# A change to a kernel

A Trainium2 kernel in raw Bass. Each change is traced through the code before it is run; then its result is given, and at the end why.

## The inputs

From the reference program:

~~~python
D_MODEL = 1024
BATCH = 1
SEQ = 256
DEPTH = 2
N_MIXERS = 2
N_RG_LAYERS = (DEPTH + 1) // 2
N_AT_LAYERS = DEPTH // 2
NORM_EPS = 1e-6
LRU_WIDTH = D_MODEL
LRU_N_BLOCKS = 4
LRU_BLOCK_W = LRU_WIDTH // LRU_N_BLOCKS
CONV_WIDTH = 4
LRU_C = 8.0
A_MIN, A_MAX = 0.9, 0.999
ATT_WIDTH = D_MODEL
N_HEADS = 8
HEAD_DIM = ATT_WIDTH // N_HEADS
ROT_DIM = HEAD_DIM // 4
ROPE_THETA = 500000.0
MOBA_BLOCK = 256
MOBA_TOPK = 3
Q_CHUNK = 16
kernel_name = "hybrid_rglru_moba_gated"
_drawn_inputs = setup_inputs
def setup_inputs(seed: int = 0) -> dict:
    key = jax.random.key(seed)
    ks = jax.random.split(key, 20)
    na, nb = N_RG_LAYERS, N_AT_LAYERS
    f32 = jnp.float32
    def nrm(k, shape, fan_in):
        return jax.random.normal(k, shape, f32) * (fan_in ** -0.5)
    a_c = jax.random.uniform(ks[9], (na, LRU_WIDTH), f32, A_MIN, A_MAX)
    a0 = a_c ** (1.0 / LRU_C)
    lam = jnp.log(a0) - jnp.log1p(-a0)
    return {
        "x": jax.random.normal(ks[0], (BATCH, SEQ, D_MODEL), f32),
        "rg_norm": 1.0 + 0.02 * jax.random.normal(ks[1], (na, D_MODEL), f32),
        "rg_w_in": nrm(ks[2], (na, D_MODEL, 2 * LRU_WIDTH), D_MODEL),
        "rg_conv_w": nrm(ks[3], (na, CONV_WIDTH, LRU_WIDTH), CONV_WIDTH),
        "rg_conv_b": 0.01 * jax.random.normal(ks[4], (na, LRU_WIDTH), f32),
        "rg_w_rgate": nrm(ks[5], (na, LRU_N_BLOCKS, LRU_BLOCK_W, LRU_BLOCK_W), LRU_BLOCK_W),
        "rg_b_rgate": 0.01 * jax.random.normal(ks[6], (na, LRU_N_BLOCKS, LRU_BLOCK_W), f32),
        "rg_w_igate": nrm(ks[7], (na, LRU_N_BLOCKS, LRU_BLOCK_W, LRU_BLOCK_W), LRU_BLOCK_W),
        "rg_b_igate": 0.01 * jax.random.normal(ks[8], (na, LRU_N_BLOCKS, LRU_BLOCK_W), f32),
        "rg_lambda": lam,
        "rg_w_out": nrm(ks[10], (na, LRU_WIDTH, D_MODEL), LRU_WIDTH),
        "at_norm": 1.0 + 0.02 * jax.random.normal(ks[11], (nb, D_MODEL), f32),
        "at_w_in": nrm(ks[12], (nb, D_MODEL, 4 * ATT_WIDTH), D_MODEL),
        "at_w_out": nrm(ks[13], (nb, ATT_WIDTH, D_MODEL), ATT_WIDTH),
        "final_norm": 1.0 + 0.02 * jax.random.normal(ks[14], (D_MODEL,), f32),
    }
def setup_inputs(seed=0):
    import zlib
    import numpy as np
    out = dict(_drawn_inputs(seed))
    spreads = {}
    factors = {'rg_norm': 6.063,
     'rg_b_rgate': 8.0,
     'rg_b_igate': 8.0,
     'at_norm': 8.0,
     'final_norm': 2.879}
    for name, (base, spread) in spreads.items():
        noise = np.random.default_rng([zlib.crc32(name.encode()), seed]).standard_normal(out[name].shape)
        drawn = base * np.exp(spread * noise) if base else spread * noise
        out[name] = __import__('jax').numpy.asarray(drawn.astype(out[name].dtype))
    for name, factor in factors.items():
        out[name] = (out[name] * factor).astype(out[name].dtype)
    return out
~~~

## The kernel

This version passes the check below. Parts that the changes do not touch are left out, as marked.

~~~python
from contextlib import ExitStack
import numpy as np
import concourse.bass as bass
from concourse import mybir
from concourse.alu_op_type import AluOpType as ALU
D = 1024
T = 256
P = 128
KT = D // P
WARM = 12
NPIECE = 4
TT = T // P
NR = 4
CW = D // NR
HT = CW // P
TAPS = 4
ROT = 32
HALF = ROT // 2
RTOP = 2 * ROT - HALF
EPS = 1e-6
SCALE = float(P) ** -0.5
NTERM = 8
NCONST = TAPS + 4
CHUNK = KT * CW
GCHUNK = HT * 2 * CW
S_XQ, S_GK, S_RV, S_OG, S_O2 = range(5)
NSLOT = 5
F32, F32R, BF16 = mybir.dt.float32, mybir.dt.float32r, mybir.dt.bfloat16
ACT = mybir.ActivationFunctionType
AX = mybir.AxisListType.X
def build(nc, x_t, w_xq, w_gk, w_ri, w_v, w_og, w_o2, consts, tables, out_t):
    ctx = ExitStack()
    with ctx:
        def sb(name, cols, dt=F32):
            return ctx.enter_context(nc.sbuf_tensor(name, [P, cols], dt))
        def sem(name):
            return ctx.enter_context(nc.semaphore(name))
        raw = [sb(f"raw{j}", CHUNK) for j in range(NSLOT)]
        whi = [sb(f"whi{j}", CHUNK, F32R) for j in range(NSLOT)]
        wlo = [sb(f"wlo{j}", CHUNK, F32R) for j in range(NSLOT)]
        xt = sb("xt", KT * T)
        hhi, hlo = sb("hhi", KT * T, F32R), sb("hlo", KT * T, F32R)
        sq = sb("sq", KT * T)
        cg = sb("cg", (NCONST + 3) * KT)
        tab = sb("tab", 2 * P + 2 * T)
        ones = sb("ones", P)
        ssum = sb("ssum", T)
        ssum2 = sb("ssum2", T)
        xn, gs = sb("xn", HT * T), sb("gs", HT * T)
        zeros = sb("zeros", 2 * T, BF16)
        warm = sb("warm", 1)
        eps, minus1 = sb("eps", 1), sb("minus1", NR * HT)
        half_b = sb("half_b", NR * HT * 2)
        lam = sb("lam", 6 * NR * HT)
        c4 = sb("c4", NR * HT * 2)
        rinv = sb("rinv", T)
        rtok = sb("rtok", 2 * TT)
        diag = sb("diag", T)
        con_v = sb("con_v", HT * NCONST)
# ... lines 60 to 67 left out
        yhi, ylo = sb("yhi", HT * T, F32R), sb("ylo", HT * T, F32R)
        rot = sb("rot", HT * T)
        vv = ix
        qT, kT = tr, ti
        pr = sb("pr", HT * 3 * P)
        pT = sb("pT", HT * 3 * P)
        mx, nb, rs, rc = (sb(n, HT * TT) for n in ("mx", "nb", "rs", "rc"))
        def psum(name):
            return ctx.enter_context(nc.psum_tensor(name, [P, 2 * T], F32))
        W = [psum(f"work{i}") for i in range(4)]
        A = [psum(f"acc{i}") for i in range(4)]
        def v3(t, n, m, at=0):
            return t[:, at:at + n * m].rearrange("p (n m) -> p n m", n=n)
        def f(t):
            return t.bitcast(F32)
        con, gn = cg[:, 0:NCONST * KT], cg[:, NCONST * KT:]
        idm, rp = tab[:, 0:2 * P], tab[:, 2 * P:]
        g_rg, g_at, g_fin = (gn[:, i * KT:(i + 1) * KT] for i in range(3))
        cos_t, sin_t = (rp[:, i * T:(i + 1) * T] for i in range(2))
        ident, mask = idm[:, 0:P], idm[:, P:2 * P]
        sums_before = (0, KT // 2 - 1, KT // 2 - 1 + KT - 1, KT - 2 + KT - 1)
        raw_in = [sem(f"raw_in{j}") for j in range(NSLOT)]
        x_in = [sem(f"x_in{c}") for c in range(NPIECE)]
        w0_in = [sem(f"w0_in{c}") for c in range(NPIECE)]
        xq_half_in = sem("xq_half_in")
        g0_in = [sem(f"g0_in{c}") for c in range(2)]
        hi_rdy = [sem(f"hi_rdy{j}") for j in range(NSLOT)]
        lo_rdy = [sem(f"lo_rdy{j}") for j in range(NSLOT)]
        used = [sem(f"used{j}") for j in range(NSLOT)]
        (c_in, i_in, piece_hi, piece_lo, diag_rdy, rb_done, rb_rdy, const_rdy, sq_rdy, ss_done, std_rdy, h_hi, h_lo, c4_rdy, ssum_step, gn_rdy, xn_rdy, lam_abs, lam_step, hb_rdy, e_lam,
         zero_done, con_v_rdy, cb_v_rdy, i_done, out_done, xc_init, conv_step, xchi_rdy,
         xclo_rdy, tr_rdy, ti_rdy, tg_rdy, a_rdy, a2_rdy, a2c_rdy, m_rdy, ix_rdy, u_rdy, scan_rdy, sg_rdy, y_rdy,
         yhi_rdy, ylo_rdy, x1_rdy, rtok_rdy, q_rdy, k_rdy, v_rdy, rope_step,
         qT_rdy, kT_rdy, s_done, masked, mx_rdy, nb_rdy, exp_rdy, rc_rdy, pr_rdy, pT_done, pT_a,
         pT_v, o_done, out_w, out_rdy, xg_rdy, ssum2_step, pool_out, pool_waited, tg1_rdy) = (sem(n) for n in (
             "c_in i_in piece_hi piece_lo diag_rdy rb_done rb_rdy const_rdy sq_rdy ss_done std_rdy h_hi h_lo c4_rdy ssum_step gn_rdy xn_rdy lam_abs lam_step hb_rdy e_lam "
             "zero_done con_v_rdy cb_v_rdy i_done out_done xc_init conv_step xchi_rdy "
             "xclo_rdy tr_rdy ti_rdy tg_rdy a_rdy a2_rdy a2c_rdy m_rdy ix_rdy u_rdy scan_rdy sg_rdy y_rdy "
             "yhi_rdy ylo_rdy x1_rdy rtok_rdy q_rdy k_rdy v_rdy rope_step "
             "qT_rdy kT_rdy s_done masked mx_rdy nb_rdy exp_rdy rc_rdy pr_rdy pT_done pT_a "
             "pT_v o_done out_w out_rdy xg_rdy ssum2_step pool_out pool_waited tg1_rdy").split())
        block = ctx.enter_context(nc.Block())
        @block.sync
        def _(sp):
            def load(j, n, dram, at, words=CHUNK, first=False):
                if not first:
                    sp.wait_ge(hi_rdy[j], n)
                    sp.wait_ge(lo_rdy[j], n)
                sp.dma_start(raw[j][:, 0:words],
                             dram[bass.ds(at, 1), :, :].rearrange("a p c -> p (a c)")).then_inc(raw_in[j], 16)
            def pieces_of(n, words):
                return [slice(c * words // n, (c + 1) * words // n) for c in range(n)]
            for c, (w, v) in enumerate(zip(pieces_of(NPIECE, KT * T), pieces_of(NPIECE, CHUNK))):
                sp.dma_start(xt[:, w], x_t[:, w]).then_inc(x_in[c], 16)
                sp.dma_start(raw[S_XQ][:, v], w_xq[0, :, v]).then_inc(w0_in[c], 16)
            for c, w in enumerate(pieces_of(2, CHUNK)):
                sp.dma_start(raw[S_GK][:, w], w_gk[0, :, w]).then_inc(g0_in[c], 16)
            sp.dma_start(tab[:, :], tables).then_inc(i_in, 16)
            sp.wait_ge(hi_rdy[S_XQ], 1)
            sp.wait_ge(lo_rdy[S_XQ], 1)
            for c, w in enumerate(pieces_of(2, CHUNK)):
                sp.dma_start(raw[S_XQ][:, w], w_xq[1, :, w]).then_inc(raw_in[S_XQ] if c else xq_half_in, 16)
                if c == 0:
                    load(S_RV, 0, w_ri, 0, GCHUNK, first=True)
            load(S_GK, 1, w_gk, 1)
            for c, w in enumerate(pieces_of(2, CHUNK)):
                sp.wait_ge(piece_lo, NPIECE + 3 + c)
                sp.dma_start(raw[S_XQ][:, w], w_xq[2, :, w]).then_inc(raw_in[S_XQ] if c else xq_half_in, 16)
            load(S_RV, 1, w_ri, 1, GCHUNK)
            load(S_OG, 0, w_og, 0, first=True)
            load(S_O2, 0, w_o2, 0, first=True)
            load(S_XQ, 3, w_xq, 3)
            load(S_GK, 2, w_gk, 2)
            load(S_RV, 2, w_ri, 2, GCHUNK)
            load(S_OG, 1, w_og, 1)
            for r in (2, 3):
                load(S_XQ, r + 2, w_xq, r + 2)
                load(S_RV, r + 1, *((w_ri, r + 1, GCHUNK) if r < NR - 1 else (w_v, 0)))
                load(S_GK, r + 1, w_gk, r + 1)
                load(S_OG, r, w_og, r)
            load(S_O2, 1, w_o2, 1)
            load(S_GK, NR + 1, w_gk, NR + 1)
            load(S_RV, NR + 1, w_v, 1)
            for r in range(1, NR):
                load(S_OG, NR + r - 1, w_og, NR + r - 1)
                if r > 1:
                    load(S_O2, r, w_o2, r)
                load(S_XQ, NR + 1 + r, w_xq, NR + 1 + r)
                if r < NR - 1:
                    load(S_GK, NR + 1 + r, w_gk, NR + 1 + r)
                    load(S_RV, NR + 1 + r, w_v, 1 + r)
            for c in range(4):
                sp.wait_ge(*((out_rdy, c + 1) if c < 3 else (pool_out, 1)))
                sp.dma_start(out_t[:, c * 2 * T:(c + 1) * 2 * T], sq[:, c * 2 * T:(c + 1) * 2 * T]).then_inc(out_w, 16)
            sp.wait_ge(out_w, 4 * 16)
        @block.gpsimd
        def _(pool):
            pool.memset(zeros[:, :], 0.0).then_inc(const_rdy, 1)
            pool.memset(ones[:, :], 1.0).then_inc(const_rdy, 1)
            pool.memset(eps[:, :], EPS).then_inc(const_rdy, 1)
            pool.memset(minus1[:, :], -1.0).then_inc(const_rdy, 1)
            pool.memset(rot[:, :], 0.0).then_inc(const_rdy, 1)
            ts, tt = pool.tensor_scalar, pool.tensor_tensor
            pool.wait_ge(c_in, 16)
            L8 = NR * HT
            con3 = v3(con, L8, NCONST)
            lam_in = con3[:, :, NCONST - 1]
            L = [lam[:, i * L8:(i + 1) * L8] for i in range(6)]
            steps = 0
            def chain(ins):
                nonlocal steps
                steps += 1
                ins.then_inc(lam_step, 1)
                pool.wait_ge(lam_step, steps)
            ts(v3(half_b, L8, 2), con3[:, :, TAPS + 1:TAPS + 3], 0.5, None, ALU.mult).then_inc(hb_rdy, 1)
            chain(ts(L[5], lam_in, 0.0, None, ALU.min))
            chain(ts(L[2], lam_in, 0.0, None, ALU.max))
            tt(L[0], L[5], L[2], ALU.subtract).then_inc(lam_abs, 1)
            def log_sigmoid():
                pool.wait_ge(e_lam, 1)
                e = L[1]
                chain(ts(L[2], e, 2.0, None, ALU.add))
# ... lines 190 to 199 left out
                c43 = v3(c4, L8, 2)
                ts(c43[:, :, 0], L[4], 4.0, None, ALU.mult).then_inc(c4_rdy, 1)
                ts(c43[:, :, 1], L[4], 8.0, None, ALU.mult).then_inc(c4_rdy, 1)
            def sum_tiles(n, tiles=KT):
                for k in range(1, tiles):
                    pool.wait_ge(sq_rdy, n * NPIECE + k // 2 + 1)
                    if k == 1 and n:
                        pool.wait_ge(ss_done, n)
                    if k > 1:
                        pool.wait_ge(ssum_step, sums_before[n] + k - 1)
                    a = sq[:, 0:T] if k == 1 else ssum[:, :]
                    tt(ssum[:, :], a, sq[:, k * T:(k + 1) * T], ALU.add).then_inc(ssum_step, 1)
            def waited():
                pool.sem_inc(pool_waited, 1)
            def conv_start(r):
                pool.wait_ge(con_v_rdy, r + 1)
                pool.wait_ge(xn_rdy, r + 1)
                waited()
                for m in range(HT):
                    c0 = m * NCONST
                    ts(xc[:, m * T:(m + 1) * T], xn[:, m * T:(m + 1) * T], con_v[:, c0 + TAPS - 1:c0 + TAPS],
                       con_v[:, c0 + TAPS:c0 + TAPS + 1], ALU.mult, ALU.add).then_inc(xc_init, 1)
            def split_lo(j, n, words=CHUNK):
                pool.wait_ge(hi_rdy[j], n + 1)
                tt(wlo[j][:, 0:words], raw[j][:, 0:words], f(whi[j])[:, 0:words], ALU.subtract).then_inc(lo_rdy[j], 1)
            def round1(r, first=False):
                pool.wait_ge(ix_rdy, r + 1)
                conv_start(r + 1)
                split_lo(S_RV, r + 1, GCHUNK)
                pool.wait_ge(tg_rdy, r + 1)
                waited()
                ts(tg[:, :], tg[:, :], 1.0, 1.0, ALU.mult, ALU.add).then_inc(tg1_rdy, 1)
                if not first:
                    pool.wait_ge(y_rdy, r)
                pool.wait_ge(tg1_rdy, r + 1)
                tt(sg[:, :], tg[:, :], gs[:, :], ALU.mult).then_inc(sg_rdy, 1)
            sum_tiles(0, KT // 2)
            log_sigmoid()
            pool.wait_ge(piece_hi, NPIECE + 4)
            pool.wait_ge(piece_lo, NPIECE + 3)
            w = slice(CHUNK // 2, CHUNK)
            tt(wlo[S_XQ][:, w], raw[S_XQ][:, w], f(whi[S_XQ])[:, w], ALU.subtract).then_inc(piece_lo, 1)
            pool.wait_ge(piece_lo, NPIECE + 4)
            pool.sem_inc(lo_rdy[S_XQ], 1)
            split_lo(S_GK, 1)
            round1(0, first=True)
            pool.wait_ge(raw_in[S_O2], 16)
            pool.tensor_copy(whi[S_O2][:, :], raw[S_O2][:, :]).then_inc(hi_rdy[S_O2], 1)
            with pool.Fori(1, NR - 1) as r:
                round1(r)
            split_lo(S_O2, 0)
            sum_tiles(1)
            split_lo(S_OG, NR - 1)
            split_lo(S_XQ, NR + 1)
            with pool.Fori(1, NR) as r:
                split_lo(S_OG, NR + r - 1)
            sum_tiles(2, KT // 2)
            pool.wait_ge(xg_rdy, NPIECE)
            pool.wait_ge(rb_rdy, 3)
            s = slice((NPIECE - 1) * 2 * T, NPIECE * 2 * T)
            tt(v3(sq, 2, T, s.start), v3(xt, 2, T, s.start),
               rinv[:, :].rearrange("p (a t) -> p a t", a=1).to_broadcast([P, 2, T]), ALU.mult).then_inc(pool_out, 1)
        @block.tensor
        def _(pe):
            def mm(o, w, x, start=False, stop=False):
                return pe.matmul(o, w, x, start=start, stop=stop, skip_group_check=True)
            def split3(o, ahi, alo, bhi, blo, start, stop):
                mm(o, ahi, bhi, start=start)
                mm(o, ahi, blo)
                return mm(o, alo, bhi, stop=stop)
            def chunk_ready(j, n):
                pe.wait_ge(hi_rdy[j], n + 1)
                pe.wait_ge(lo_rdy[j], n + 1)
            def project(j, n, bank, wait_h=0, between={}, pieces=None):
                if pieces is None:
                    chunk_ready(j, n)
                for k in range(KT):
                    if k in between:
                        between[k]()
                    if pieces and k % (KT // pieces[0]) == 0:
                        pe.wait_ge(piece_hi, pieces[1] + pieces[0] * k // KT + 1)
                        pe.wait_ge(piece_lo, pieces[1] + pieces[0] * k // KT + 1)
                    if wait_h:
                        pe.wait_ge(h_hi, (wait_h - 1) * KT + k + 1)
                        pe.wait_ge(h_lo, (wait_h - 1) * KT + k + 1)
                    for m in range(HT):
                        w = slice(k * CW + m * P, k * CW + m * P + P)
                        h = slice(k * T, (k + 1) * T)
                        last = split3(bank[:, m * T:(m + 1) * T], whi[j][:, w], wlo[j][:, w], hhi[:, h], hlo[:, h],
                                      k == 0 and m == 0, k == KT - 1)
                last.then_inc(used[j], 1)
            def project_tok(j, n, bank):
                chunk_ready(j, n)
                for k in range(KT):
                    for t in range(TT):
                        w = slice(k * CW, (k + 1) * CW)
                        h = slice(k * T + t * P, k * T + t * P + P)
                        last = split3(bank[:, t * CW:(t + 1) * CW], hhi[:, h], hlo[:, h], whi[j][:, w], wlo[j][:, w],
                                      k == 0 and t == 0, k == KT - 1)
                last.then_inc(used[j], 1)
            def clear_acc():
                for a in A:
                    last = mm(a[:, :], zeros[:, 0:P], zeros[:, :], start=True)
                last.then_inc(zero_done, 1)
            def project_out(j, n, yn, last_of_layer=False, y_hi=yhi, y_lo=ylo, between={}):
                chunk_ready(j, n)
                pe.wait_ge(yhi_rdy, yn + 1)
                pe.wait_ge(ylo_rdy, yn + 1)
                for c in range(KT):
                    if c in between:
                        between[c]()
                    for k in range(HT):
                        w = slice(k * D + c * P, k * D + c * P + P)
                        y = slice(k * T, (k + 1) * T)
                        last = split3(A[c // 2][:, (c % 2) * T:(c % 2 + 1) * T], whi[j][:, w], wlo[j][:, w],
                                      y_hi[:, y], y_lo[:, y], False, last_of_layer and k == HT - 1)
                    if last_of_layer and c % 2 == 1 and c < KT - 1:
                        last.then_inc(out_done, 1)
                last.then_inc(used[j], 1)
            def sum_squares(n, bank, parts):
                pe.wait_ge(ssum_step, sums_before[n + 1])
                if len(parts) > 1:
                    pe.wait_ge(ssum2_step, KT // 2 - 1)
                for a in parts:
                    for t in range(TT):
                        last = mm(bank[:, t:t + 1], a[:, t * P:(t + 1) * P], ones[:, 0:1],
                                  start=a is ssum and t == 0, stop=a is parts[-1])
                last.then_inc(ss_done, 1)
            def sum_last_squares():
                for k in (*range(KT // 2, KT - 2), None, KT - 2, KT - 1):
                    if k is None:
                        pe.wait_ge(ssum_step, sums_before[3])
                    elif k % 2 == 0:
                        pe.wait_ge(sq_rdy, 2 * NPIECE + k // 2 + 1)
                    for t in range(TT):
                        a, at = (ssum, 0) if k is None else (sq, k * T)
                        last = mm(W[1][:, t:t + 1], a[:, at + t * P:at + (t + 1) * P], ones[:, 0:1],
                                  start=k == KT // 2 and t == 0, stop=k == KT - 1)
                last.then_inc(ss_done, 1)
            def broadcast_rms(n, bank):
                pe.wait_ge(diag_rdy, n + 1)
                mm(bank[:, 0:T], ones[:, :], diag[:, :], start=True, stop=True).then_inc(rb_done, 1)
            pe.wait_ge(const_rdy, 1)
            for i in range(WARM):
                mm(W[3][:, :], zeros[:, 0:P], zeros[:, :], start=True, stop=True)
            def gates(r, first=False):
                chunk_ready(S_RV, r)
                pe.wait_ge(xchi_rdy, r + 1)
                pe.wait_ge(xclo_rdy, r + 1)
                if first:
                    pe.wait_ge(rb_rdy, 1)
                else:
                    pe.wait_ge(tr_rdy, r)
                    pe.wait_ge(ti_rdy, r)
                for g in (1, 0):
                    for m in range(HT):
                        for k in range(HT):
                            w = slice(k * 2 * CW + g * CW + m * P, k * 2 * CW + g * CW + m * P + P)
                            x = slice(k * T, (k + 1) * T)
                            last = split3(W[2 + g][:, m * T:(m + 1) * T], whi[S_RV][:, w], wlo[S_RV][:, w],
                                          xchi[:, x], xclo[:, x], m == 0 and k == 0, k == HT - 1)
                    last.then_inc(i_done if g else used[S_RV], 1)
            def next_branch(r):
                pe.wait_ge(xn_rdy, r)
                project(S_XQ, r, W[0])
            def this_gate(r):
                pe.wait_ge(gn_rdy, r)
                project(S_GK, r, W[1])
            project(S_XQ, 0, W[0], wait_h=1, pieces=(NPIECE, 0))
# ... lines 369 to 371 left out
            gates(0, first=True)
            pe.wait_ge(xn_rdy, 2)
            clear_acc()
            with pe.Fori(1, NR - 1) as r:
# ... lines 376 to 383 left out
            def pv(r):
                pe.wait_ge(pT_a, r + 1)
                pe.wait_ge(pT_v, r + 1)
                for h in range(HT):
                    mm(W[1][:, h * T:(h + 1) * T], vv[:, h * P:(h + 1) * P], pT[:, h * 3 * P:h * 3 * P + T], start=True)
                    last = mm(W[1][:, h * T + P:(h + 1) * T], vv[:, CW + h * P:CW + (h + 1) * P],
                              pT[:, h * 3 * P + T:(h + 1) * 3 * P], stop=True)
                last.then_inc(o_done, 1)
            def scores(r):
                pe.wait_ge(qT_rdy, r + 1)
                pe.wait_ge(kT_rdy, r + 1)
                pe.wait_ge(v_rdy, r + 1)
                for h, b in ((0, 3), (1, 0)):
                    mm(W[b][:, 0:P], qT[:, h * T:h * T + P], kT[:, h * T:h * T + P], start=True, stop=True)
                    mm(W[b][:, P:3 * P], qT[:, h * T + P:(h + 1) * T], kT[:, h * T:(h + 1) * T],
                       start=True, stop=True).then_inc(s_done, 1)
            def key(r):
                pe.wait_ge(gn_rdy, r + NR)
                project(S_GK, r + NR, W[2])
# ... lines 403 to 419 left out
            def next_query(r):
                pe.wait_ge(exp_rdy, 4 * r)
                project(S_XQ, r + NR, W[0])
# ... lines 423 to 445 left out
        def _(act):
            def split_hi(j, n, words=CHUNK, slot_free=False):
                act.wait_ge(raw_in[j], 16 * n if j in (S_XQ, S_GK) else 16 * n + 16)
                if not slot_free:
                    act.wait_ge(used[j], n)
                nc.scalar.activation(whi[j][:, 0:words], raw[j][:, 0:words], ACT.Copy).then_inc(hi_rdy[j], 1)
# ... lines 452 to 456 left out
            def h_high(k, gain):
                nc.scalar.activation(hhi[:, k * T:(k + 1) * T], xt[:, k * T:(k + 1) * T], ACT.Copy,
                                     scale=gain[:, k:k + 1]).then_inc(h_hi, 1)
            def squares(c):
                s = slice(c * KT * T // NPIECE, (c + 1) * KT * T // NPIECE)
                nc.scalar.activation(sq[:, s], xt[:, s], ACT.Square).then_inc(sq_rdy, 1)
            def piece_high(j, c, n):
                w = slice(c * CHUNK // n, (c + 1) * CHUNK // n)
                nc.scalar.activation(whi[j][:, w], raw[j][:, w], ACT.Copy).then_inc(piece_hi, 1)
            def whole_high(j, n):
                act.wait_ge(piece_hi, n)
                act.sem_inc(hi_rdy[j], 1)
# ... lines 469 to 486 left out
            def rms(n, bank):
                act.wait_ge(ss_done, n + 1)
                nc.scalar.activation(rtok[:, 0:TT], bank[:, 0:TT], ACT.Sqrt, bias=eps[:, :], scale=1.0 / D)\
                    .then_inc(std_rdy, 1)
            def keep_rms(n, bank):
                act.wait_ge(rb_done, n + 1)
                nc.scalar.activation(rinv[:, :], bank[:, 0:T], ACT.Copy).then_inc(rb_rdy, 1)
# ... lines 494 to 512 left out
            def round1(r, first=False, last=False):
                def gate_tanh():
                    act.wait_ge(gn_rdy, r + 1)
                    if not first:
                        act.wait_ge(sg_rdy, r)
                    nc.scalar.activation(tg[:, :], gs[:, :], ACT.Tanh, scale=0.5).then_inc(tg_rdy, 1)
# ... lines 519 to 530 left out
                if not last:
                    split_hi(S_RV, r + 1, GCHUNK)
                act.wait_ge(tr_rdy, r + 1)
                if not first:
                    act.wait_ge(scan_rdy, HT * r)
                    act.wait_ge(m_rdy, r)
                for i, (dst, rdy) in enumerate(((a2, a2_rdy), (av, a_rdy))):
                    for m in range(HT):
# ... lines 539 to 541 left out
                if not last:
                    gate_tanh()
                act.wait_ge(a2c_rdy, r + 1)
                if not first:
                    act.wait_ge(u_rdy, r)
                nc.scalar.activation(mv[:, :], a2[:, :], ACT.Sqrt, bias=1.0, scale=-1.0).then_inc(m_rdy, 1)
                if last:
                    gate_tanh()
# ... lines 550 to 560 left out
            for c in range(NPIECE):
                act.wait_ge(x1_rdy, c + 1)
                h_high(2 * c, g_at)
                h_high(2 * c + 1, g_at)
                squares(c)
            rms(1, W[1])
            split_hi(S_RV, NR)
            act.wait_ge(rtok_rdy, 2)
            def token_scaled(dst, bank, rdy):
                for t in range(TT):
                    ins = nc.scalar.activation(dst(t), bank[:, t * CW:(t + 1) * CW], ACT.Copy,
                                               scale=rtok[:, TT + t:TT + t + 1])
                ins.then_inc(rdy, 1)
            def round2(r, first=False, last=False):
# ... lines 575 to 581 left out
                if not first:
                    act.wait_ge(o_done, r)
                token_scaled(lambda t: vv[:, t * CW:(t + 1) * CW], W[3], v_rdy)
                split_hi(S_XQ, n + 1)
                for h, b in ((0, 3), (1, 0)):
                    act.wait_ge(nb_rdy, 2 * r + h + 1)
                    if not first:
                        act.wait_ge(pT_done, 2 * r)
                        act.wait_ge(rc_rdy, 2 * r)
                    for t in range(TT):
                        s = slice(0, P) if t == 0 else slice(P, 3 * P)
                        nc.scalar.activation(pr[:, h * 3 * P + s.start:h * 3 * P + s.stop], W[b][:, s], ACT.Exp,
                                             bias=nb[:, h * TT + t:h * TT + t + 1], scale=SCALE,
                                             accum_out=rs[:, h * TT + t:h * TT + t + 1]).then_inc(exp_rdy, 1)
                act.wait_ge(pT_done, 2 * r + 1)
                nc.scalar.activation(pT[:, 0:3 * P], W[1][:, 0:3 * P], ACT.Copy).then_inc(pT_a, 1)
                act.wait_ge(gn_rdy, n + 1)
                nc.scalar.activation(tg[:, :], gs[:, :], ACT.Tanh, scale=0.5).then_inc(tg_rdy, 1)
                if not last:
                    split_hi(S_GK, n + 1)
                    split_hi(S_RV, n + 1)
            round2(0, first=True)
            with act.Fori(1, NR - 1) as r:
                round2(r)
            round2(NR - 1, last=True)
            nc.scalar.activation(warm[:, :], eps[:, :], ACT.Sqrt)
            for c in range(NPIECE):
                act.wait_ge(x1_rdy, NPIECE + c + 1)
                squares(c)
            rms(2, W[1])
            keep_rms(2, W[1])
        @block.vector
        def _(dve):
            tt, stt, ts = nc.vector.tensor_tensor, nc.vector.scalar_tensor_tensor, nc.vector.tensor_scalar
            def split_lo(j, n, words=CHUNK):
                dve.wait_ge(hi_rdy[j], n + 1)
                tt(wlo[j][:, 0:words], raw[j][:, 0:words], f(whi[j])[:, 0:words], ALU.subtract)\
                    .then_inc(lo_rdy[j], 1)
            dve.wait_ge(c_in, 16)
            def h_low(k, gain, n):
                s = slice(k * T, (k + 1) * T)
                dve.wait_ge(h_hi, n * KT + k + 1)
                stt(hlo[:, s], xt[:, s], gain[:, k:k + 1], f(hhi)[:, s], ALU.mult, ALU.subtract).then_inc(h_lo, 1)
            def piece_low(j, c, n, count):
                w = slice(c * CHUNK // n, (c + 1) * CHUNK // n)
                dve.wait_ge(piece_hi, count)
                tt(wlo[j][:, w], raw[j][:, w], f(whi[j])[:, w], ALU.subtract).then_inc(piece_lo, 1)
            def whole_low(j, count):
                dve.wait_ge(piece_lo, count)
                dve.sem_inc(lo_rdy[j], 1)
            for c in range(NPIECE):
                h_low(2 * c, g_rg, 0)
# ... lines 634 to 639 left out
            def inverse_rms(n):
                dve.wait_ge(std_rdy, n + 1)
                if n:
                    dve.wait_ge(rb_done, n)
                nc.vector.reciprocal(rtok[:, TT:2 * TT], rtok[:, 0:TT]).then_inc(rtok_rdy, 1)
                dve.wait_ge(rtok_rdy, n + 1)
                for t in range(TT):
                    ins = ts(diag[:, t * P:(t + 1) * P], ident, rtok[:, TT + t:TT + t + 1], None, ALU.mult)
                ins.then_inc(diag_rdy, 1)
            for k in range(KT // 2 + 1, KT):
                i = k - KT // 2
                if i > 1:
                    dve.wait_ge(ssum2_step, i - 1)
                dve.wait_ge(sq_rdy, k // 2 + 1)
                a = sq[:, KT // 2 * T:(KT // 2 + 1) * T] if i == 1 else ssum2[:, :]
                tt(ssum2[:, :], a, sq[:, k * T:(k + 1) * T], ALU.add).then_inc(ssum2_step, 1)
            piece_low(S_XQ, 0, 2, NPIECE + 3)
            dve.wait_ge(i_in, 16)
            inverse_rms(0)
            split_lo(S_RV, 0, GCHUNK)
            def normalise(dst, bank):
                return tt(v3(dst, HT, T), v3(bank, HT, T),
                          rinv[:, :].rearrange("p (a t) -> p a t", a=1).to_broadcast([P, HT, T]), ALU.mult)
            def branch(r, bank):
                nc.vector.tensor_copy(con_v[:, :], v3(con, NR, HT * NCONST)[:, bass.ds(r, 1), :]
                                      .rearrange("p a c -> p (a c)")).then_inc(con_v_rdy, 1)
                dve.wait_ge(used[S_XQ], r + 1)
                normalise(xn, bank).then_inc(xn_rdy, 1)
            def gate(r):
                dve.wait_ge(used[S_GK], r + 1)
                normalise(gs, W[1]).then_inc(gn_rdy, 1)
            def conv(r):
                dve.wait_ge(con_v_rdy, r + 1)
                dve.wait_ge(xn_rdy, r + 1)
                for i in range(1, TAPS):
                    for m in range(HT):
                        dve.wait_ge(xc_init, HT * r + m + 1)
                        if i > 1:
                            dve.wait_ge(conv_step, 6 * r + (i - 2) * HT + m + 1)
                        c = m * NCONST + TAPS - 1 - i
                        o = xc[:, m * T + i:(m + 1) * T]
                        stt(o, xn[:, m * T:(m + 1) * T - i], con_v[:, c:c + 1], o, ALU.mult, ALU.add)\
                            .then_inc(conv_step, 1)
            def y_split(n, other):
                y_hi, y_lo = (xchi, xclo) if other else (yhi, ylo)
                dve.wait_ge(y_rdy, n + 1)
                nc.vector.tensor_copy(y_hi[:, :], yy[:, :]).then_inc(yhi_rdy, 1)
                dve.wait_ge(yhi_rdy, n + 1)
                tt(y_lo[:, :], yy[:, :], f(y_hi)[:, :], ALU.subtract).then_inc(ylo_rdy, 1)
            def gate_constants(r):
                for src, at in ((half_b, 0), (c4, HT * 2)):
                    nc.vector.tensor_copy(cb_v[:, at:at + HT * 2], v3(src, NR, HT * 2)[:, bass.ds(r, 1), :]
                                          .rearrange("p a c -> p (a c)")).then_inc(cb_v_rdy, 1)
            def conv_split(r):
                dve.wait_ge(conv_step, 6 * r + 6)
                nc.vector.tensor_copy(xchi[:, :], xc[:, :]).then_inc(xchi_rdy, 1)
                dve.wait_ge(xchi_rdy, r + 1)
                tt(xclo[:, :], xc[:, :], f(xchi)[:, :], ALU.subtract).then_inc(xclo_rdy, 1)
# ... lines 698 to 756 left out
            def residual(c, n):
                if c < 3:
                    dve.wait_ge(out_done, 3 * n + c + 1)
                else:
                    dve.wait_ge(*((used[S_XQ], 2 * NR + 1) if n else (used[S_O2], 1)))
                s = slice(c * 2 * T, (c + 1) * 2 * T)
                tt(xt[:, s], A[c][:, :], xt[:, s], ALU.add).then_inc(x1_rdy, 1)
            for c in range(5):
                if c < 4:
                    residual(c, 0)
                if c > 0:
                    for k in (2 * c - 2, 2 * c - 1):
                        dve.wait_ge(x1_rdy, c)
                        h_low(k, g_at, 1)
            inverse_rms(1)
            def silu_out(r, first=False, last=False):
                dve.wait_ge(o_done, r + 1)
                dve.wait_ge(sg_rdy, NR + r + 1)
                stt(yy[:, :], W[1][:, :], 0.5, sg[:, :], ALU.mult, ALU.mult).then_inc(y_rdy, 1)
                if not first and not last:
                    dve.wait_ge(used[S_O2], r + 1)
                y_split(NR + r, last)
            def on_heads(table, at, n):
                return table[at:at + n, :].rearrange("p (a t) -> p a t", a=1).to_broadcast([n, HT, T])
            def rotate(r, steps, slot, bank, dst, read, rdy):
# ... lines 782 to 784 left out
                def part(x, at, n):
                    return x[at:at + n, :].rearrange("p (a t) -> p a t", a=HT)
                for src, to in ((0, ROT), (ROT, 0)):
                    tt(part(rot, to, HALF), part(dst, src, HALF), on_heads(sin_t, src, HALF), ALU.mult)\
                        .then_inc(rope_step, 1)
                dve.wait_ge(rope_step, 6 * r + steps + 2)
                tt(part(dst, 0, RTOP), part(dst, 0, RTOP), on_heads(cos_t, 0, RTOP), ALU.mult).then_inc(rope_step, 1)
                dve.wait_ge(rope_step, 6 * r + steps + 3)
                tt(dst[0:RTOP, :], dst[0:RTOP, :], rot[0:RTOP, :], ALU.add).then_inc(rdy, 1)
            def round2(r, first=False, last=False):
                n = r + NR
                if first:
                    split_lo(S_RV, n)
                    dve.wait_ge(rb_rdy, 2)
                    dve.wait_ge(const_rdy, 5)
                rotate(r, 0, S_XQ, W[0], qT, q_rdy, qT_rdy)
                rotate(r, 3, S_GK, W[2], kT, k_rdy, kT_rdy)
                if not first:
                    split_lo(S_O2, r)
                for h, b in ((0, 3), (1, 0)):
                    dve.wait_ge(s_done, 2 * r + h + 1)
                    dia = W[b][:, :].rearrange("p (n m) -> p n m", n=2)[:, :, 0:P]
                    tt(dia, dia, mask.rearrange("p (a m) -> p a m", a=1).to_broadcast([P, 2, P]), ALU.add)\
                        .then_inc(masked, 1)
                    dve.wait_ge(masked, 2 * r + h + 1)
                    nc.vector.reduce_max(mx[:, h * TT:h * TT + 1], W[b][:, 0:P], AX).then_inc(mx_rdy, 1)
                    nc.vector.reduce_max(mx[:, h * TT + 1:h * TT + 2], W[b][:, P:3 * P], AX).then_inc(mx_rdy, 1)
                    dve.wait_ge(mx_rdy, 4 * r + 2 * h + 2)
                    ts(nb[:, h * TT:(h + 1) * TT], mx[:, h * TT:(h + 1) * TT], -SCALE, None, ALU.mult)\
                        .then_inc(nb_rdy, 1)
                for h in range(HT):
                    dve.wait_ge(exp_rdy, 4 * r + 2 * h + 2)
                    nc.vector.reciprocal(rc[:, h * TT:(h + 1) * TT], rs[:, h * TT:(h + 1) * TT]).then_inc(rc_rdy, 1)
                    dve.wait_ge(rc_rdy, 2 * r + h + 1)
                    for t in range(TT):
                        s = slice(h * 3 * P, h * 3 * P + P) if t == 0 else slice(h * 3 * P + P, (h + 1) * 3 * P)
                        ts(pr[:, s], pr[:, s], rc[:, h * TT + t:h * TT + t + 1], None, ALU.mult).then_inc(pr_rdy, 1)
                dve.wait_ge(used[S_OG], n)
                normalise(gs, W[2]).then_inc(gn_rdy, 1)
                dve.wait_ge(pT_done, 2 * r + 2)
                nc.vector.tensor_copy(pT[:, 3 * P:6 * P], W[3][:, 0:3 * P]).then_inc(pT_v, 1)
                if not first:
                    split_lo(S_XQ, n + 1)
                dve.wait_ge(tg_rdy, NR + r + 1)
                dve.wait_ge(gn_rdy, n + 1)
                stt(sg[:, :], tg[:, :], 1.0, gs[:, :], ALU.add, ALU.mult).then_inc(sg_rdy, 1)
                if not last:
                    split_lo(S_GK, n + 1)
                    split_lo(S_RV, n + 1)
                silu_out(r, first, last)
            round2(0, first=True)
            with dve.Fori(1, NR - 1) as r:
                round2(r)
            round2(NR - 1, last=True)
            for c in range(4):
                residual(c, 1)
            for c in range(NPIECE):
                dve.wait_ge(sq_rdy, 2 * NPIECE + c + 1)
                for k in (2 * c, 2 * c + 1):
                    ins = ts(xt[:, k * T:(k + 1) * T], xt[:, k * T:(k + 1) * T], g_fin[:, k:k + 1], None, ALU.mult)
                ins.then_inc(xg_rdy, 1)
            inverse_rms(2)
            dve.wait_ge(rb_rdy, 3)
            for c in range(NPIECE - 1):
                dve.wait_ge(xg_rdy, c + 1)
                tt(v3(sq, 2, T, c * 2 * T), v3(xt, 2, T, c * 2 * T),
                   rinv[:, :].rearrange("p (a t) -> p a t", a=1).to_broadcast([P, 2, T]), ALU.mult).then_inc(out_rdy, 1)
def kernel(x, rg_norm, rg_w_in, rg_conv_w, rg_conv_b, rg_w_rgate, rg_b_rgate, rg_w_igate, rg_b_igate, rg_lambda,
           rg_w_out, at_norm, at_w_in, at_w_out, final_norm):
    import concourse.bacc as bacc
    from concourse.bass_utils import run_bass_kernel_spmd
    c = np.ascontiguousarray
    f32 = np.float32
    def chunks(w):
        n = w.shape[1] // CW
        return w.reshape(KT, P, n, CW).transpose(2, 1, 0, 3).reshape(n, P, CHUNK)
    def rows(w):
        return w.reshape(NR, HT, P, D).transpose(0, 2, 1, 3).reshape(NR, P, CHUNK)
    out1, out2 = rows(np.asarray(rg_w_out)[0]), rows(np.asarray(at_w_out)[0])
    w_in, w_at = chunks(np.asarray(rg_w_in)[0]), chunks(np.asarray(at_w_in)[0])
    qk_heads = (2 * NR, P, KT, HT, P)
    ri = np.stack([np.asarray(rg_w_rgate)[0], np.asarray(rg_w_igate)[0]], 2)
    ri = ri.reshape(NR, HT, P, 2 * CW).transpose(0, 2, 1, 3).reshape(NR, P, GCHUNK)
    per_channel = np.stack([*np.asarray(rg_conv_w)[0], np.asarray(rg_conv_b)[0], np.asarray(rg_b_rgate)[0].reshape(D),
                            np.asarray(rg_b_igate)[0].reshape(D), np.asarray(rg_lambda)[0]])
    inv_freq = f32(500000.0) ** (-np.arange(0, ROT, 2, dtype=f32) / f32(ROT))
    ang = np.arange(T, dtype=f32)[:, None] * inv_freq[None, :]
    cos, sin = np.cos(ang).astype(f32).T, np.sin(ang).astype(f32).T
    rope = np.zeros((P, 2, T), f32)
    rope[HALF:ROT, 0] = 1
    for at, sign in ((0, 1), (ROT, -1)):
        rope[at:at + HALF, 0], rope[at:at + HALF, 1] = cos, sign * sin
    dims = np.r_[0:HALF, ROT:ROT + HALF, HALF:ROT, ROT + HALF:P]
    causal = np.where(np.tril(np.ones((P, P), bool)), f32(0), f32(-3e38)).astype(f32)
    w_at[:2 * NR] = w_at[:2 * NR].reshape(qk_heads)[..., dims].reshape(2 * NR, P, CHUNK)
    arrays = {
        "x_t": np.asarray(x)[0].T.reshape(KT, P, T).transpose(1, 0, 2).reshape(P, KT * T),
        "w_xq": np.concatenate([w_in[:NR], w_at[:NR], out2[NR - 1:]]),
        "w_gk": np.concatenate([w_in[NR:], w_at[NR:2 * NR]]),
        "w_ri": ri,
        "w_v": w_at[2 * NR:3 * NR],
        "w_og": np.concatenate([out1[:NR - 1], w_at[3 * NR:]]),
        "w_o2": np.concatenate([out1[NR - 1:], out2[:NR - 1]]),
        "consts": np.concatenate([
            per_channel.reshape(NCONST, KT, P).transpose(2, 1, 0).reshape(P, KT * NCONST),
            np.stack([np.asarray(rg_norm)[0], np.asarray(at_norm)[0], np.asarray(final_norm)])
              .reshape(3, KT, P).transpose(2, 0, 1).reshape(P, 3 * KT)], 1),
        "tables": np.concatenate([np.eye(P, dtype=f32), causal, rope.reshape(P, 2 * T)], 1),
    }
    arrays = {k: c(v) for k, v in arrays.items()}
    nc = bacc.Bacc("TRN2", target_bir_lowering=False, num_devices=1)
    ins = [nc.dram_tensor(k, v.shape, mybir.dt.from_np(v.dtype), kind="ExternalInput").ap() for k, v in arrays.items()]
    out = nc.dram_tensor("out_t", (P, KT * T), F32, kind="ExternalOutput").ap()
    build(nc, *ins, out)
    r = run_bass_kernel_spmd(nc, [arrays], core_ids=[0])
    o = r.results[0]["out_t"]
    return o.reshape(P, KT, T).transpose(2, 1, 0).reshape(1, T, D)
~~~

## The check

Each version is built for the chip and then run in the instruction-level simulator with its race detector on. The run must end, and the outputs must be finite and agree with the reference within bounds. A version can fail by a data race, a semaphore race, a deadlock, NaN or inf, wrong values, a read of memory that it has not written, or a refusal by the build. The simulator fills memory that was never written with NaN and refuses most reads of bytes that still belong to an earlier tile.

## Change 1, to the kernel above

~~~diff
--- before.py
+++ after.py
@@ -844,11 +844,11 @@
                     ins = ts(xt[:, k * T:(k + 1) * T], xt[:, k * T:(k + 1) * T], g_fin[:, k:k + 1], None, ALU.mult)
                 ins.then_inc(xg_rdy, 1)
             inverse_rms(2)
-            dve.wait_ge(rb_rdy, 3)
+            dve.wait_ge(rb_done, 3)
             for c in range(NPIECE - 1):
                 dve.wait_ge(xg_rdy, c + 1)
                 tt(v3(sq, 2, T, c * 2 * T), v3(xt, 2, T, c * 2 * T),
-                   rinv[:, :].rearrange("p (a t) -> p a t", a=1).to_broadcast([P, 2, T]), ALU.mult).then_inc(out_rdy, 1)
+                   W[1][:, 0:T].rearrange("p (a t) -> p a t", a=1).to_broadcast([P, 2, T]), ALU.mult).then_inc(out_rdy, 1)
 def kernel(x, rg_norm, rg_w_in, rg_conv_w, rg_conv_b, rg_w_rgate, rg_b_rgate, rg_w_igate, rg_b_igate, rg_lambda,
            rg_w_out, at_norm, at_w_in, at_w_out, final_norm):
     import concourse.bacc as bacc
~~~

### Trace

1. Hunk 1, first line: on the vector queue `dve.wait_ge(rb_rdy, 3)` becomes `dve.wait_ge(rb_done, 3)`. Hunk 1, second line: the second input of the final `tt` changes from `rinv` (SBUF) to `W[1][:, 0:T]` (PSUM), broadcast to [P, 2, T], for c = 0, 1, 2. The destination `sq`, the input `xt` and the increment `out_rdy` stay.

2. Who raises `rb_done`? The printed increment is in `broadcast_rms`: `mm(bank[:, 0:T], ones[:, :], diag[:, :], start=True, stop=True).then_inc(rb_done, 1)`. It is attached to the matmul, so it fires on completion. Values are 1 for n = 0, 2 for n = 1 and 3 for n = 2. The call for n = 2 is in left-out tensor lines; `rms(2, W[1])` and `keep_rms(2, W[1])` both name `W[1]` for that round. Value 3 therefore follows the third broadcast, which needs `diag_rdy` at 3 from `inverse_rms(2)`, issued before the new wait. No cycle arises.

3. Are the values in the PSUM bank right? `keep_rms` computes `rinv = Copy(bank[:, 0:T])` with no scale or bias. Thus `W[1][:, 0:T]` holds the same fp32 values, T = 256 columns, 1 KiB of a 2 KiB bank. The matmul writes all 128 partitions over those columns with `start=True`. Nothing unwritten is read, and the product is unchanged.

4. Is the operand legal? VectorE may read PSUM, and here only one tensor input is PSUM; `xt` is in SBUF and `sq` is the SBUF output. Shapes are [P, 2, T] on all three, with the same broadcast form as before. The limit of one PSUM input is kept.

5. Does dropping the `rb_rdy` wait expose the `sq` writes? The tensor engine reads `sq` and `ssum` in `sum_last_squares`, whose last matmul raises `ss_done`. `rms(2)` waits for that, then raises `std_rdy`, and `inverse_rms(2)` waits for `std_rdy` 3. The `sq` reads have finished by then. ACT wrote `sq` in `squares(c)`, and each `sq_rdy` up to 12 is awaited in the `xg_rdy` loop. The `sq` hazards close without `rb_rdy`.

6. `xt` for c = 0, 1, 2: `dve.wait_ge(xg_rdy, c + 1)` remains, covering the scaling writes. GpSimd still waits `rb_rdy` 3 before using `rinv` for the last piece, and ACT still raises it. The stores wait `out_rdy` 1 to 3 and `pool_out` 1, so these paths are intact.

7. Who else touches bank `W[1]` after `rb_done` reaches 3? ACT: `act.wait_ge(rb_done, n + 1)` with n = 2, then `nc.scalar.activation(rinv[:, :], bank[:, 0:T], ACT.Copy).then_inc(rb_rdy, 1)`. VectorE: `dve.wait_ge(rb_done, 3)`, then c = 0 reads `W[1][:, 0:T]`. Does anything order these two? The old line did: `rb_rdy` 3 comes from the completion of the ACT copy. Now both queues are released by the same matmul increment. The wait `xg_rdy` 1 was satisfied earlier by VectorE's own work and does not involve the ACT copy. No other wait stands between them.

8. Do the accesses overlap? The ACT copy streams 256 elements per partition, and the first vector `tt` streams 2 * 256 = 512, repeating the columns; c = 1 and c = 2 follow. Both cover partitions 0 to 127, hence all four quadrants of one bank. If ACT is idle at its wait, as the short queue after `rms(2, W[1])` implies, both start together.

9. Is read against read harmless? There is no byte-level conflict. The Trainium skill's "PSUM — Partial Sum Buffer" page says the contrary about the bank: ScalarE read with VectorE read of one bank and quadrant raises `PSUM_COLLISION` and can return wrong data. Neighbouring printed code separates such reads: `pT_a` copies from `W[1]` on ACT while `pT_v` copies from `W[3]` on VectorE, and `exp` reads come after `nb_rdy`. Step 7 found no comparable ordering here.

10. Weighing: semaphore counts, legality, contents and liveness hold. The fault met first is the unordered pair on bank `W[1]`, ACT's `keep_rms(2)` read and VectorE's first output multiply, released by the same `rb_done` value. It should be reported as a PSUM bank conflict. The remaining doubt is whether the detector counts two reads; if it does not, the version would pass, since the values are identical.

Verdict before the run: it fails with a data race (chance of passing: 24 in 100).

### Result

The version failed with a data race.

~~~text
PsumBankConflict: PSUM bank conflict (core 0): DVE READ(work1) and the earlier Activation READ(work1) both use PSUM bank 1, partitions 0-31, and nothing orders them: the earlier instruction is Activation instruction #157 and engine DVE is only synchronized with Activation instructions through #156.
Prior Instruction I-2170 : ACT Activation wait:S[rb_done]>=3 out=[dt.float32@rinv_set:[[256, 128], [1, 256]]] in=[dt.float32@work1_set:[[512, 128], [1, 256]], 0, 1, 0] func=ActivationFunctionType.Copy  update:S[rb_rdy]++1
Current Instruction I-2724 : DVE TensorTensor wait:S[xg_rdy]>=1 out=[dt.float32@sq_set:[[2048, 128], [1, 512]]] in=[dt.float32@xt_set:[[2048, 128], [1, 512]], dt.float32@work1_set:[[512, 128], [0, 2], [1, 256]]] op=AluOpType.mult  update:S[out_rdy]++1
~~~

## Trying a fix

Step 7 found this fault. DVE I-2724 and Activation I-2170 both read work1 after `rb_done` 3; DVE knows Activation only through #156, not #157. The repair orders the copy's completion before the multiplies: the replaced wait is the faulty line, so only it returns; the PSUM operand stays.

~~~diff
--- before.py
+++ after.py
@@ -845,5 +845,5 @@
                 ins.then_inc(xg_rdy, 1)
             inverse_rms(2)
-            dve.wait_ge(rb_done, 3)
+            dve.wait_ge(rb_rdy, 3)
             for c in range(NPIECE - 1):
                 dve.wait_ge(xg_rdy, c + 1)
~~~

`rb_rdy` 3 is raised by the completed ACT copy, which itself waited for `rb_done` 3, so it orders both the ACT read and the broadcast matmul before the three vector reads. GpSimd uses only `rinv`, and the printed lines show no later use of `W[1]`. The count was reached in the passing version, so no new deadlock is expected. The small doubt is a second bank conflict hidden by the first, or a transitive ordering that goes uncounted. Chance of passing: 96 in 100.

The patched version passed the check.

The pass confirms that waiting for `rb_rdy` 3 orders the vector reads after ACT's copy, and that the count is reached; the patched version was not run on a chip. The patch cures the fault and keeps the PSUM operand. It gives up half of the change: the early release by `rb_done` and any overlap with the copy. ACT's copy could instead wait for `out_rdy` 3, which would order GpSimd's last piece after the vector reads; that was not tried.

## Why change 1 failed

The deciding rule, in both the message and the Trainium skill's PSUM page, is that two engines may not access one bank and quadrant at once, reads included. In the original, the wait for the finished copy and the SBUF source `rinv` each kept DVE off the bank during the copy. That page records mostly wrong data for colliding ScalarE and VectorE reads, so a run on a chip can give wrong values; this kernel was not run there.

The trace in hindsight. The verdict was right. Step 7 decided it: one matmul increment releases both readers and no wait orders them. Step 9 correctly applied the bank rule to two reads.

Step 2 rested on the left-out `broadcast_rms` calls for the count of 3, and step 3 on the same lines for the bank contents; the message's ACT wait `S[rb_done]>=3` and input `work1` agree with both. Step 5 recounts correctly: `2 * NPIECE + c + 1` ends at 12.

The first result settles step 10's doubt, since the detector counts a read against a read. The trace named no second fault, and the patched version showed none.

To carry over. When a consumer is moved from an SBUF copy to the PSUM source and its wait from the copy's semaphore to the matmul's, check whether the copying engine still reads that bank in the same quadrants. Without an order between them, two reads of one bank and quadrant by different engines conflict.
